# A change to a kernel

A Trainium2 kernel in raw Bass. Each change is traced through the code before it is run; then its result is given, and at the end why.

## The inputs

From the reference program:

~~~python
D_MODEL = 1024
BATCH = 1
SEQ = 128
DEPTH = 1
DEC_BATCH = 1
DEC_SEQ = 256
PAST_LEN = 128
GRID_W = 64
ATTN_HEADS = 8
KV_HEADS = 2
HEAD_DIM = 64
ATTN_WIDTH = ATTN_HEADS * HEAD_DIM
KV_WIDTH = KV_HEADS * HEAD_DIM
ROPE_THETA = 10000.0
Q_BLOCK = 128
GLA_HEADS = 4
GLA_DK = 64
GLA_DV = 128
GLA_K_WIDTH = GLA_HEADS * GLA_DK
GLA_V_WIDTH = GLA_HEADS * GLA_DV
GLA_GATE_RANK = 16
GLA_TAU = 16.0
GLA_CHUNK = 64
N_BRANCHES = 2
IN_WIDTHS = (ATTN_WIDTH, KV_WIDTH, KV_WIDTH, GLA_K_WIDTH, GLA_K_WIDTH, GLA_V_WIDTH, GLA_V_WIDTH,
             2 * GLA_GATE_RANK, N_BRANCHES * D_MODEL)
IN_TOTAL = (ATTN_WIDTH + 2 * KV_WIDTH + 2 * GLA_K_WIDTH + 2 * GLA_V_WIDTH
            + 2 * GLA_GATE_RANK + N_BRANCHES * D_MODEL)
N_GROUPS = 4
EXPERTS_PER_GROUP = 8
N_EXPERTS = N_GROUPS * EXPERTS_PER_GROUP
D_EXPERT = 256
TOP_K_INNER = 2
DEEPNORM_ALPHA = (2.0 * DEPTH) ** 0.25
DEEPNORM_BETA = (8.0 * DEPTH) ** -0.25
LN_EPS = 1e-6
RMS_EPS = 1e-6
~~~

The reference program's inputs, by name, type and shape:

~~~text
x_prompt: float32 [1, 128, 1024]
x_sample: float32 [1, 256, 1024]
cache_k: float32 [1, 1, 128, 2, 64]
cache_v: float32 [1, 1, 128, 2, 64]
state_gla_fwd: float32 [1, 1, 4, 64, 128]
state_gla_bwd: float32 [1, 1, 4, 64, 128]
c: float32 [1, 1024]
c_ctx: float32 [1024]
w_ada: float32 [1, 1024, 6144]
b_ada: float32 [1, 6144]
w_in: float32 [1, 1024, 4384]
q_norm: float32 [1, 64]
k_norm: float32 [1, 64]
gla_w_gate: float32 [1, 2, 16, 256]
gla_b_gate: float32 [1, 2, 256]
gla_norm: float32 [1, 128]
w_br_attn: float32 [1, 512, 1024]
w_br_gla: float32 [1, 512, 1024]
w_out: float32 [1, 1024, 1024]
ln1_g: float32 [1, 1024]
ln1_b: float32 [1, 1024]
router_group_w: float32 [1, 1024, 4]
router_group_b: float32 [1, 4]
router_expert_w: float32 [1, 1024, 32]
router_expert_b: float32 [1, 32]
exp_w_gate: float32 [1, 32, 1024, 256]
exp_w_up: float32 [1, 32, 1024, 256]
exp_w_down: float32 [1, 32, 256, 1024]
ln2_g: float32 [1, 1024]
ln2_b: float32 [1, 1024]
~~~

## The kernel

This version passes the check below. Parts that the changes do not touch are left out, as marked.

~~~python
import numpy as np
from contextlib import ExitStack
import concourse.bass as bass
from concourse import mybir
fp32 = mybir.dt.float32
u32 = mybir.dt.uint32
ALU = mybir.AluOpType
ACT = mybir.ActivationFunctionType
AX = mybir.AxisListType
P = 128
D = 1024
KT = D // P
N_LAT, N_CTX, N_PAST = 256, 128, 128
LAT_TILES, TILES = N_LAT // P, (N_LAT + N_CTX) // P
CTX = TILES - 1
TOKENS = TILES * P
HALF = 512
HEADS, KV, HD = 8, 2, 64
GH, DK, DV = 4, 64, 128
PAIRS = GH // 2
CHUNK = 64
RANK = 16
GROUPS, EPG, NE, DE = 4, 8, 32, 256
TOPK = 2
SLOT_ROWS = 64
ROUNDS = TOKENS // SLOT_ROWS
ALPHA = 2.0 ** 0.25
EPS = 1e-6
TAU = 16.0
BIG = 1.0e30
IN_WIDTHS = (HEADS * HD, KV * HD, KV * HD, GH * DK, GH * DK, GH * DV, GH * DV, 2 * RANK, 2 * D)
OFF = [0]
for _w in IN_WIDTHS:
    OFF.append(OFF[-1] + _w)
KVL = 2 * KV * HD + 2 * RANK
CONSTS = dict(ident=P, incl_f=P, incl_b=P, excl_f=P, excl_b=P, before=P, ones=P,
              chunks=2, selcol=2, ropeC=LAT_TILES * HD, ropeS=LAT_TILES * HD,
              iota=NE, iota_rows=P, ids=TOPK * TILES * 2, unused=2 * NE, mhalf=8)
EMPTY = 4096.0
CAT = {}
# ... lines 41 to 44 left out
NCONST = _at
LAST = 2
CHECK = 28
SERIAL = 29
def constants():
    c = np.zeros((P, NCONST + TOKENS), np.float32)
    def put(name, a):
        a = np.asarray(a, np.float32).reshape(P, -1)
        c[:, CAT[name]:CAT[name] + a.shape[1]] = a
# ... lines 54 to 88 left out
WEIGHTS = ([("ada", 0)]
           + [(x, 0) for x in ("kvl", "gqk", "vg", "q", "rg")] + [("mg", n) for n in range(4)]
           + [("br", n) for n in range(2)])
MGC = 4
PROJ = [(x, n, i) for x, n in WEIGHTS if x in ("kvl", "gqk", "vg", "q", "rg") for i in range(TILES)] \
    + [("mg", n, c) for n in range(4) for c in range(MGC)]
FIRST_MG = 5 * TILES
HEAD_JOBS = [(i, h) for i in (2, 0, 1) for j in range(HEADS // KV) for h in (j, j + HEADS // KV)]
AFTER = {j: [] for j in range(len(PROJ))}
# ... lines 98 to 112 left out
LAG = 2
PAIRED = HEADS // KV
ATT_ORDER = {2: 1, 0: 2, 1: 3}
# ... lines 116 to 132 left out
SIG_JOB = FIRST_MG + 12
SIG_BULK = (slice(0, 4), slice(8, 12), slice(4, 8), slice(12, 13))
SIG_READY = [2] * 4 + [4, 5, 6, 7]
STEPS = [x for j in range(len(PROJ)) for x in AFTER[j]]
FILL_START = 6
FILL_NORM, FILL_ROUTER, FILL_RANK, FILL_GATHER = 4, 5, 2, 4
class Banks:
    def __init__(self, ring, banks, full, read, jobs, uses, known=None):
        self.at = dict(known or {})
        for n, job in enumerate(jobs):
            b = ring[n % len(ring)]
            self.at[job] = (banks[b], full[b], read[b], uses[b])
            uses[b] += 1
    def bank(self, *job):
        return self.at[job][0]
    def claim(self, pe, *job):
        bank, _, read, k = self.at[job]
        if k:
            pe.wait_ge(read, k)
        return bank
    def filled(self, ins, *job):
        ins.then_inc(self.at[job][1], 1)
    def wait_full(self, eng, *job):
        bank, full, _, k = self.at[job]
        eng.wait_ge(full, k + 1)
        return bank
    def was_read(self, ins, *job):
        ins.then_inc(self.at[job][2], 1)
    def wait_read(self, eng, *job):
        eng.wait_ge(self.at[job][2], self.at[job][3] + 1)
HALVED = ("kvl", "gqk")
def first_jobs():
    jobs = {("modc", g): 7 for g in range(2)}
    jobs.update({("xT", 0, 0): 0, ("xT", 0, 1): 1, ("xT", 1, 0): 3, ("xT", 1, 1): 0, ("xT", 2, 0): 1, ("xT", 2, 1): 3})
    jobs.update({("ada", n): 2 for n in (0, 2, 1, 3, 4)})
    for kind, ring in zip(HALVED, ((4, 5, 6), (3, 0, 1))):
        jobs.update({("proj", kind, 0, i): ring[i] for i in range(TILES)})
    return jobs
# ... lines 171 to 183 left out
        elif kind in ("lr", "z", "kT", "qT", "gT", "pT", "score", "rows"):
# ... lines 185 to 188 left out
def main_jobs():
    jobs = []
    for j, x in enumerate(PROJ):
        jobs += [("proj",) + x for _ in range(x[0] not in HALVED)] + [step for step in AFTER[j] if step[0] == "ada" and step[1] > 4]
    jobs += [("br", c, m) for c in range(KT) for m in range(2)]
    jobs += [("wo", n, i) for i in range(TILES) for n in range(2)] + [("router",)]
    return jobs
def program(nc, T):
    ctx = ExitStack()
    with ctx:
        def sb(name, shape, dt=fp32):
            return ctx.enter_context(nc.sbuf_tensor(name, shape, dt))
        def sem(name):
            return ctx.enter_context(nc.semaphore(name))
        cst = sb("cst", [P, NCONST])
        def const(name, a=0, b=None):
            return cst[:, CAT[name] + a:CAT[name] + (CONSTS[name] if b is None else b)]
# ... lines 206 to 229 left out
        W = sb("W", [P, 2, KT * HALF])
        X = sb("X", [P, 24576])
# ... lines 232 to 235 left out
        def carve(*shape):
            n = int(np.prod(shape))
            a = X[:, at[0]:at[0] + n]
            at[0] += n
            assert at[0] <= 24576
            names = [f"x{k}" for k in range(len(shape))]
            if len(shape) > 1:
                a = a.rearrange(f"p ({' '.join(names)}) -> p {' '.join(names)}",
                                **dict(zip(names[1:], shape[1:])))
            return a
# ... lines 246 to 251 left out
        E = carve(3, 2, GH * DK)
# ... lines 253 to 256 left out
        A = carve(2, GH, P)
# ... lines 258 to 284 left out
        xr = lambda i: Y2[:, i, :]
# ... lines 286 to 291 left out
        SLOTW = 3 * KT * DE
        Wflat = W[:, :, :].rearrange("p a b -> p (a b)")
        eslot = [X[:, s * SLOTW:(s + 1) * SLOTW] for s in range(3)] + [Wflat[:, 0:SLOTW]]
        NSLOT = len(eslot)
        OVER = 2
        NY = 2
        KD = KT * DE
        def views(gate, up, down0, down1):
            return ([a.rearrange("p (k n) -> p k n", k=KT) for a in (gate, up)], [down0, down1])
        ebuf = [views(a[:, 0:KD], a[:, KD:2 * KD], a[:, 2 * KD:2 * KD + D], a[:, 2 * KD + D:3 * KD]) for a in eslot]
        PARTED = NSLOT + 1
# ... lines 303 to 306 left out
        NBUF = len(ebuf)
# ... lines 308 to 310 left out
        G = y0[:, 0:NSLOT * HALF].rearrange("p (b n) -> p b n", b=NSLOT)
# ... lines 312 to 353 left out
        h2_d = nc.dram_tensor("h2_rows", [TOKENS * 2, HALF], fp32).ap()
        mod_d = nc.dram_tensor("modulation_rows", [2, 8 * HALF], fp32).ap()
        yp_d = nc.dram_tensor("pair_rows", [TOPK * TOKENS * 2, HALF], fp32).ap()
        banks = [ctx.enter_context(nc.psum_tensor(f"bank{i}", [P, HALF], fp32)) for i in range(8)]
# ... lines 358 to 365 left out
        acc = [[banks[0], banks[3]], [banks[4], banks[7]], [banks[5], banks[2]]]
        S = {n: sem(n) for n in (
            "consts_in cond_in params_in states_in zeros_set cond_exp cond_silu x_normed pow_asked "
            "pow_done dve_step small_in kprepped qk_decayed at_masked intra_done gla_full gla_read "
            "negmax_ready q_ready pv_done gout_exp att_ready p_ready gated merged_ready mg_sig ln1_in h2_ready "
            "h2_stored exp_asked exp_done ln2_in both_ready rank_ready zeros_g lexp logg_ready "
            "onehot_ready tables_full idx_ready xTe_full xTe_ready gu_full silu_ready hid_ready hT_full "
            "hT_ready y_full y_ready moe_done ctx_out out_ready out_done table_step z_ready added "
            "settled mod_stored mod_in gate2_in slots_done round_done weights_asked weights_full "
            "w_step cleared zeros_y tok_in sel_ready alpha_ready acc_full gate_in up_in ctx_added").split()}
        x_in = [sem(f"x_in{i}") for i in range(TILES)]
        xr_in = [sem(f"xr_in{i}") for i in range(TILES)]
        fin_in = [sem(f"fin_in{i}") for i in range(TILES)]
        w_in = [sem(f"w_in{j}") for j in range(2)]
        w_free = [sem(f"w_free{j}") for j in range(2)]
        early_in = {n: sem(f"early_in{n}") for n in (1, 2, 3)}
        ada_in = [sem(f"ada_in{b}") for b in range(3)]
        half_in = {kind: sem(f"half_in_{kind}") for kind in HALVED}
        h_ready = [sem(f"h_ready{g}") for g in range(2)]
        wout_in = [sem(f"wout_in{j}") for j in range(2)]
        b_in = [sem(f"b_in{j}") for j in range(4)]
        ew_in = [sem(f"ew_in{j}") for j in range(len(ebuf))]
        ed_in = [sem(f"ed_in{j}") for j in range(len(ebuf))]
        O = {n: sem(f"over_{n}") for n in (
# ... lines 390 to 393 left out
        WJ = {w: j for j, w in enumerate(WEIGHTS)}
# ... lines 395 to 398 left out
        def bias_home(n):
            if n in (2, 3):
                return (og, tg)[n - 2], b_in[n], 16
            return abias[:, n % 2, :], b_in[n % 2], 16 * (n // 2 + 1 if n < 2 else n // 2)
        def stream(i):
            return 0 if i < LAT_TILES else 1
        block = ctx.enter_context(nc.Block())
        def load_part(eng, name, g, e, s, landed):
            src = T[name][0].rearrange("e (p k) n -> p e k n", k=KT)
            eng.dma_start(ebuf[s][0][g], pick(src, e)).then_inc(landed, 16)
        def load_gate_up(eng, e, s, landed):
            for g, name in enumerate(("exp_w_gate", "exp_w_up")):
                load_part(eng, name, g, e, s, landed)
        def load_down(eng, e, s, landed):
            if s == PARTED:
                for h in range(2):
                    eng.dma_start(ebuf[s][1][h], T["exp_w_down"][0, e].rearrange("(p h) n -> h p n", h=2)[h]).then_inc(landed, 16)
                return
            both_halves = whole[s][:, 2 * KD:3 * KD].rearrange("p (h n) -> p h n", h=2)
            src = T["exp_w_down"][0].rearrange("e (p h) n -> p e h n", h=2)
            eng.dma_start(both_halves, pick(src, e)).then_inc(landed, 16)
        def down_target(n):
            return (32 if n % NBUF == PARTED else 16) * (n // NBUF + 1)
        def pick(src, e):
            a = src[:, e:e + 1] if isinstance(e, int) else src[:, bass.ds(e, 1)]
            names = "a b c d"[0:2 * (len(a.shape) - 2) - 1]
            return a.rearrange(f"p e {names} -> p (e {names.split()[0]}) {' '.join(names.split()[1:])}")
        SENT = NE - LAST
        def settle(eng):
            eng.sem_inc(S["settled"], 1)
        def overflow(eng, again):
            eng.wait_ge(S["rank_ready"], 1)
            most = eng.value_load(maxu[0:1, 0:1], min_val=0, max_val=TOKENS)
            with eng.If(most > SLOT_ROWS):
                with eng.Fori(1, ROUNDS) as r:
                    with eng.If(r * SLOT_ROWS < most):
                        again(r)
        @block.sync
        def _(sp):
            sp.dma_start(cst[:, :], T["consts"][:, 0:NCONST]).then_inc(S["consts_in"], 16)
            def small_loads():
# ... lines 440 to 456 left out
                for d, src in enumerate((T["state_gla_fwd"], T["state_gla_bwd"])):
                    for hh in range(2):
                        sp.dma_start(Sl[hh * DK:(hh + 1) * DK, d, :, hh * DV:(hh + 1) * DV],
                                      src[0, 0].rearrange("(a b) d e -> b d a e", b=2)[hh]).then_inc(S["states_in"], 16)
            wi = T["w_in"][0].rearrange("(k p) n -> p k n", p=P)
            wa = T["w_ada"][0].rearrange("(p k) n -> p k n", k=KT)
            for i in range(TILES):
                src = T["x_sample"][0, i * P:(i + 1) * P, :] if i < LAT_TILES else T["x_prompt"][0]
                sp.dma_start(x[:, i, :], src).then_inc(x_in[i], 16)
            def load_early(n):
                sp.dma_start(early[n].rearrange("p (k n) -> p k n", k=KT), wa[:, :, n * HALF:(n + 1) * HALF])\
                    .then_inc(early_in[n], 16)
            def load_half(kind, g, landed):
                buf = W[:, WJ[kind, 0] % 2, :]
                ks = slice(4 * g, 4 * g + 4)
                if kind == "kvl":
                    w = buf[:, 0:KT * KVL].rearrange("p (k n) -> p k n", k=KT)
                    sp.dma_start(w[:, ks, 0:2 * KV * HD], wi[:, ks, OFF[1]:OFF[3]]).then_inc(landed, 16)
                    sp.dma_start(w[:, ks, 2 * KV * HD:KVL], wi[:, ks, OFF[7]:OFF[8]]).then_inc(landed, 16)
                else:
                    w = buf.rearrange("p (k n) -> p k n", k=KT)
                    sp.dma_start(w[:, ks, :], wi[:, ks, OFF[3]:OFF[3] + HALF]).then_inc(landed, 16)
            for j, (kind, n) in enumerate(WEIGHTS):
                buf = W[:, j % 2, :]
# ... lines 481 to 528 left out
            load_down(sp, 4, 4, ed_in[4])
            sp.wait_ge(S["h2_stored"], 16 * TILES)
            side.wait_full(sp, "hT", TILES - 1, 1)
            load_part(sp, "exp_w_up", 1, PARTED, PARTED, ew_in[PARTED])
            def refill_down(n):
                if n >= NBUF:
                    sp.wait_ge(S["y_full"], n - NBUF + 1)
                load_down(sp, n, n % NBUF, ed_in[n % NBUF])
            for n in range(NBUF, NE):
                if n == SERIAL + 1:
                    refill_down(SERIAL)
                sp.wait_ge(S["gu_full"], n - NBUF + 1)
                if n < NE - 1:
                    load_gate_up(sp, n, n % NBUF, ew_in[n % NBUF])
                else:
                    load_part(sp, "exp_w_gate", 0, n, n % NBUF, S["gate_in"])
                    load_part(sp, "exp_w_up", 1, n, n % NBUF, S["up_in"])
                if n == NBUF:
                    sp.dma_start(tokr, T["consts"][:, NCONST:]).then_inc(S["tok_in"], 16)
                refill_down(n - 1 if n <= SERIAL else n)
            def again(r):
                sp.wait_ge(S["round_done"], r)
                settle(sp)
                with sp.Fori(0, NE) as it:
                    sp.wait_ge(O["turn"], (r - 1) * NE + it + 1)
                    settle(sp)
                    load_gate_up(sp, it, OVER, O["w_in"])
                    load_down(sp, it, OVER, O["d_in"])
            overflow(sp, again)
# ... lines 558 to 571 left out
        def _(pool):
# ... lines 573 to 579 left out
            def power(n):
                asked[0] += 1
                pool.wait_ge(S["pow_asked"], asked[0])
                nc.gpsimd.tensor_tensor(rstd[:, 0:n], ss[:, 0:n], const("mhalf", 0, n), ALU.pow)\
                    .then_inc(S["pow_done"], 1)
# ... lines 585 to 620 left out
            def gather_rows(n):
                pool.indirect_dma_start(G[:, n % NSLOT, :], None, h2_d,
                                        bass.IndirectOffsetOnAxis(ap=gidx[:, n:n + 1], axis=0),
                                        bounds_check=2 * TOKENS - 1, oob_is_err=False).then_inc(g_in[n % NSLOT], 16)
            def scatter_rows(n, landed):
                pool.indirect_dma_start(yp_d, bass.IndirectOffsetOnAxis(ap=sidx[:, n:n + 1], axis=0),
                                        Yo[:, n % NY, :], None,
                                        bounds_check=2 * TOPK * TOKENS - 1, oob_is_err=False)\
                    .then_inc(landed, 16)
# ... lines 630 to 678 left out
            nc.gpsimd.tensor_tensor(fin(CTX, 0), fin(CTX, 0), fin(CTX, 1), ALU.add).then_inc(S["ctx_added"], 1)
# ... lines 680 to 682 left out
        def _(dve):
            V = nc.vector
            steps = [0]
            told = {}
            def step(ins):
                steps[0] += 1
                ins.then_inc(S["dve_step"], 1)
                dve.wait_ge(S["dve_step"], steps[0])
            def tell(ins, name):
                told[name] = told.get(name, 0) + 1
                ins.then_inc(S[name], 1)
                dve.wait_ge(S[name], told[name])
            powers = [0]
            def ask_power(out, in_, scale, shift):
                powers[0] += 1
                V.tensor_scalar(out, in_, scale, shift, ALU.mult, ALU.add).then_inc(S["pow_asked"], 1)
            def power(out, in_, scale, shift):
                ask_power(out, in_, scale, shift)
                dve.wait_ge(S["pow_done"], powers[0])
            def norm(src, dst):
                for g in range(2):
                    step(V.bn_stats(stats[:, g, :], src[:, g * HALF:(g + 1) * HALF]))
                step(V.bn_aggr(mv[:, :], stats[:, :, :].rearrange("p a b -> p (a b)")))
                power(ss[:, 0:1], mv[:, 1:2], 1.0, EPS)
                return V.tensor_scalar(dst, src, mv[:, 0:1], rstd[:, 0:1], ALU.subtract, ALU.mult)
            def half_stats(src, g):
                return V.bn_stats(stats[:, g, :], src[:, g * HALF:(g + 1) * HALF])
# ... lines 710 to 724 left out
            def per_head(src, h):
                return src.rearrange("p (h d) -> p h d", h=h)
            def rms(src, h, w, scale, shift, gain):
                n = h * w
                step(V.tensor_tensor(t1[:, 0:n], src, src, ALU.mult))
                step(V.tensor_reduce(ss[:, 0:h], per_head(t1[:, 0:n], h), AX.X, ALU.add))
                power(ss[:, 0:h], ss[:, 0:h], scale, shift)
                step(V.tensor_tensor(per_head(src, h), per_head(src, h),
                                     rstd[:, 0:h].unsqueeze(2).to_broadcast([P, h, w]), ALU.mult))
                return V.tensor_tensor(per_head(src, h), per_head(src, h),
                                       gain.unsqueeze(1).to_broadcast([P, h, w]), ALU.mult)
            def rope(src, h, i):
                n, w4 = h * HD, HD // 4
                C = const("ropeC", i * HD, (i + 1) * HD).unsqueeze(1).to_broadcast([P, h, HD])
                sn = const("ropeS", i * HD, (i + 1) * HD).rearrange("p (a b c) -> p a b c", a=2, b=2)
                step(V.tensor_tensor(per_head(t1[:, 0:n], h), per_head(src, h), C, ALU.mult))
                v = src.rearrange("p (h a b c) -> p h a b c", h=h, a=2, b=2)
                o = t2[:, 0:n].rearrange("p (h a b c) -> p h a b c", h=h, a=2, b=2)
                for b in range(2):
                    step(V.tensor_tensor(o[:, :, :, b, :], v[:, :, :, 1 - b, :],
                                         sn[:, :, b, :].unsqueeze(1).to_broadcast([P, h, 2, w4]), ALU.mult))
                step(V.tensor_tensor(t1[:, 0:n], t1[:, 0:n], t2[:, 0:n], ALU.add))
            def modulation(n):
                bank = main.wait_full(dve, "ada", n)
                bias, landed, target = bias_home(n)
                dve.wait_ge(landed, target)
                if n == 11:
                    dve.wait_ge(S["mod_stored"], 16 * 4)
                ins = V.tensor_tensor(part[:, n % 4, :], bank[:, :], bias, ALU.add)
                main.was_read(ins, "ada", n)
# ... lines 755 to 761 left out
            def normed(i):
                dve.wait_ge(x_in[i], 16)
                tell(norm(x[:, i, :], x[:, i, :]), "x_normed")
# ... lines 765 to 788 left out
            def block_rows(hh):
                return slice(hh * DK, (hh + 1) * DK)
# ... lines 791 to 927 left out
                tell(V.tensor_tensor(mT[:, :, c, :], by_tile[0], by_tile[1], ALU.add), "merged_ready")
            for i in range(TILES):
                for n in range(2):
                    cols = slice(n * HALF, (n + 1) * HALF)
                    dve.wait_ge(S["mod_in"], 16 * 6)
                    bank = main.wait_full(dve, "wo", n, i)
                    ins = V.tensor_tensor(x1(i)[:, cols], bank[:, :], g1b[:, stream(i), cols], ALU.mult)
                    main.was_read(ins, "wo", n, i)
                    main.wait_read(dve, "wo", n, i)
                    dve.wait_ge(xr_in[i], 16)
                    step(V.scalar_tensor_tensor(x1(i)[:, cols], xr(i)[:, cols], ALPHA, x1(i)[:, cols],
                                                ALU.mult, ALU.add))
                    step(half_stats(x1(i), n))
                dve.wait_ge(S["ln1_in"], 32)
                step(norm_affine(x1(i), x1(i), ln1(0), ln1(1), have_stats=True))
                normed = PTr[:, 0:2, :].rearrange("p a n -> p (a n)")
                tell(norm_affine(x1(i), normed, sc2b[:, stream(i), :], sh2b[:, stream(i), :], halves=h2_halves(i)),
                     "h2_ready")
            bank = main.wait_full(dve, "router")
# ... lines 947 to 951 left out
            def wide(a, n):
                return a.unsqueeze(2).to_broadcast([P, TILES, n])
            def ramp(n):
                return const("iota", 0, n).unsqueeze(1).to_broadcast([P, TILES, n])
            def first_of(values, best, tmp, out, n):
                step(V.tensor_tensor(tmp, values, wide(best, n), ALU.is_equal))
                step(V.scalar_tensor_tensor(tmp, tmp, -64.0, ramp(n), ALU.mult, ALU.add))
                step(V.tensor_reduce(rv[:, 7, :], tmp, AX.X, ALU.min))
                step(V.tensor_tensor(out, tmp, wide(rv[:, 7, :], n), ALU.is_equal))
# ... lines 961 to 991 left out
            def tables(r):
# ... lines 993 to 1000 left out
                V.tensor_copy(back[:, :], banks[4][:, 0:NE]).then_inc(ready, 1)
                V.tensor_scalar(rkj, rkj, -float(SLOT_ROWS), None, ALU.add).then_inc(S["table_step"], 1)
                dve.wait_ge(S["table_step"], r + 1)
                if not isinstance(r, int):
                    row_weights(r)
            def row_weights(r):
                lat, ctx = (wl, wc) if isinstance(r, int) else (wlo, wco)
                V.tensor_scalar(ctx[:, :], banks[4][:, NE:2 * NE], 2.0 * N_LAT, None, ALU.is_ge).then_inc(S["w_step"], 1)
                dve.wait_ge(S["w_step"], 3 * r + 1)
                V.tensor_tensor(ctx[:, :], ctx[:, :], banks[4][:, 2 * NE:3 * NE], ALU.mult).then_inc(S["w_step"], 1)
                dve.wait_ge(S["w_step"], 3 * r + 2)
                V.tensor_tensor(lat[:, :], banks[4][:, 2 * NE:3 * NE], ctx[:, :], ALU.subtract).then_inc(S["w_step"], 1)
                dve.wait_ge(S["w_step"], 3 * r + 3)
            tables(0)
            step(V.tensor_copy(gf[:, :], banks[4][:, NE:2 * NE]))
# ... lines 1016 to 1029 left out
            def gate_times_up(n):
                dve.wait_ge(S["silu_ready"], n + 1)
                V.tensor_tensor(hid, sg, gub[n % 2][:, P:2 * P], ALU.mult).then_inc(S["hid_ready"], 1)
            def hidden(n):
                dve.wait_ge(S["hT_full"], n + 1)
                V.tensor_copy(hidT, banks[1][:, 0:P]).then_inc(S["hT_ready"], 1)
            def gains(n):
                if n:
                    dve.wait_ge(S["y_ready"], n)
                step(V.tensor_scalar(gw, g2r[:, 0, :], wl[:, n:n + 1], None, ALU.mult))
                step(V.scalar_tensor_tensor(gw, g2r[:, 1, :], wc[:, n:n + 1], gw, ALU.mult, ALU.add))
            def evict(n):
                dve.wait_ge(S["y_full"], n + 1)
                if n < NY:
                    dve.wait_ge(S["cleared"], 16 * LAST)
                else:
                    dve.wait_ge(scattered[n % NY], (n // NY) * 16)
                V.tensor_tensor(Yo[:, n % NY, :], banks[6][:, :], gw, ALU.mult).then_inc(S["y_ready"], 1)
            def add_pair(i):
                dve.wait_ge(fin_in[i], 32)
                V.tensor_tensor(fin(i, 0), fin(i, 0), fin(i, 1), ALU.add).then_inc(S["added"], 1)
            def experts(r):
                dve.wait_ge(S["y_ready"], CHECK)
                tables(r)
                settle(dve)
                with dve.Fori(0, NE) as it:
# ... lines 1056 to 1058 left out
                    dve.wait_ge(O["gw_step"], 4 * n + 2)
                    V.tensor_scalar(gw, g2r[:, 0, :], wnow[:, 0:1], None, ALU.mult).then_inc(O["gw_step"], 1)
                    dve.wait_ge(O["gw_step"], 4 * n + 3)
                    V.scalar_tensor_tensor(gw, g2r[:, 1, :], wnow[:, 1:2], gw, ALU.mult, ALU.add)\
# ... lines 1063 to 1067 left out
                    dve.wait_ge(O["gw_step"], 4 * n + 4)
                    dve.wait_ge(O["y_full"], n + 1)
                    settle(dve)
                    V.tensor_tensor(Yoo, banks[6][:, :], gw, ALU.mult).then_inc(O["y_ready"], 1)
                    dve.wait_ge(O["y_ready"], n + 1)
                    settle(dve)
            dve.wait_ge(S["gate2_in"], 16 * 4)
            gate_times_up(0)
            for n in range(NE):
                if n == CHECK:
                    overflow(dve, experts)
                hidden(n)
                if n < SERIAL and n + 1 < NE:
                    gate_times_up(n + 1)
                gains(n)
                if n == NE - 1:
                    add_pair(0)
                evict(n)
                if n >= SERIAL and n + 1 < NE:
                    gate_times_up(n + 1)
                if n == NBUF:
                    dve.wait_ge(S["tok_in"], 16)
                    for e in range(LAST):
                        ins = V.tensor_scalar(sel[e], tokr, gf[:, SENT + e:SENT + e + 1], None, ALU.is_equal)
                    ins.then_inc(S["sel_ready"], 1)
                    V.tensor_scalar(alphaI, ident, ALPHA, None, ALU.mult).then_inc(S["alpha_ready"], 1)
            add_pair(1)
            dve.wait_ge(S["ln2_in"], 32)
            for i in range(TILES):
                f = fin(i, 0)
                dve.wait_ge(S["acc_full"], i + 1)
                for h in range(2):
                    ins = V.bn_stats(stats[:, h, :], acc[i][h][:, :])
# ... lines 1101 to 1117 left out
        def _(act):
            A_ = nc.scalar.activation
# ... lines 1120 to 1122 left out
            def bias_rows(n):
                bias, landed, _ = bias_home(n)
                act.dma_start(bias[0:2, :], T["b_ada"][0:1, n * HALF:(n + 1) * HALF].to_broadcast([2, HALF]))\
                    .then_inc(landed, 16)
            def ada_half(h):
                n, ks = 4 + h // 2, slice(4 * (h % 2), 4 * (h % 2) + 4)
                act.dma_start(ada_ring[h % 3].rearrange("p (k n) -> p k n", k=4),
                              T["w_ada"][0].rearrange("(p k) n -> p k n", k=KT)[:, ks, n * HALF:(n + 1) * HALF])\
                    .then_inc(ada_in[h % 3], 16)
# ... lines 1132 to 1135 left out
            def x_columns(i):
                for g in range(2):
                    bank = side.wait_full(act, "xT", i, g)
                    side.was_read(A_(hT[:, i, 4 * g:4 * g + 4, :].rearrange("p k t -> p (k t)"), bank[:, :], ACT.Copy),
                                  "xT", i, g)
# ... lines 1141 to 1149 left out
            def evict_projection(j):
                kind, n, i = PROJ[j]
                bank = main.wait_full(act, "proj", kind, n, i)
                dst = {"kvl": lambda: kvl[:, i, :], "gqk": lambda: gqk[:, i].rearrange("p a b -> p (a b)"),
                       "vg": lambda: vg[:, i, :], "q": lambda: q[:, i, :], "rg": lambda: rg[:, i, :],
                       "mg": lambda: mgs[:, MGC * n + i, :]}[kind]()
                ins = A_(dst, bank[:, 0:dst.shape[1]], ACT.Sigmoid if j > SIG_JOB else ACT.Copy)
                main.was_read(ins, "proj", kind, n, i)
                if j > SIG_JOB:
                    main.wait_read(act, "proj", kind, n, i)
                    act.sem_inc(S["mg_sig"], 1)
# ... lines 1161 to 1247 left out
                        .then_inc(S["mod_in"], 16)
            for o in range(2):
                for st in range(2):
                    act.dma_start(g2r[o * SLOT_ROWS:(o + 1) * SLOT_ROWS, st, :],
                                  mod_d[st:st + 1, (6 + o) * HALF:(7 + o) * HALF].to_broadcast([SLOT_ROWS, HALF]))\
                        .then_inc(S["gate2_in"], 16)
            main.wait_full(act, "br", KT - 1, 1)
            for t in range(TILES):
                src = T["x_sample"][0, t * P:(t + 1) * P, :] if t < LAT_TILES else T["x_prompt"][0]
                act.dma_start(xr(t), src).then_inc(xr_in[t], 16)
            act.wait_ge(S["merged_ready"], KT)
            for j in range(2):
                act.dma_start(ln1(j), (T["ln1_g"], T["ln1_b"])[j].to_broadcast([P, D])).then_inc(S["ln1_in"], 16)
            for i in range(TILES):
                for g in range(2):
                    bank = side.wait_full(act, "hT", i, g)
                    side.was_read(A_(h2T[:, i, 4 * g:4 * g + 4, :].rearrange("p k t -> p (k t)"), bank[:, :], ACT.Copy),
                                  "hT", i, g)
            act.wait_ge(S["h2_ready"], TILES)
# ... lines 1267 to 1271 left out
            A_(rv[:, 3, :], rv[:, 3, :], ACT.Exp).then_inc(S["exp_done"], 1)
            def tokens(b, done):
                A_(xTe[:, b].rearrange("p k n -> p (k n)"), banks[0][:, :], ACT.Copy).then_inc(done, 1)
            def experts(r):
                with act.Fori(0, NE) as it:
                    n = (r - 1) * NE + it
                    act.wait_ge(O["xTe_full"], n + 1)
                    settle(act)
                    A_(xTo, banks[0][:, :], ACT.Copy).then_inc(O["xTe_ready"], 1)
                    act.wait_ge(O["gu_full"], n + 1)
                    settle(act)
                    A_(sgo, banks[5][:, 0:P], ACT.Silu).then_inc(O["silu_ready"], 1)
            act.wait_ge(S["xTe_full"], 1)
            tokens(0, S["xTe_ready"])
            for n in range(NE):
                act.wait_ge(S["gu_full"], n + 1)
                if n:
                    act.wait_ge(S["hid_ready"], n)
                A_(sg, gub[n % 2][:, 0:P], ACT.Silu).then_inc(S["silu_ready"], 1)
                if n + 1 < NE:
                    act.wait_ge(S["xTe_full"], n + 2)
                    tokens((n + 1) % 2, S["xTe_ready"])
                if n == CHECK:
                    overflow(act, experts)
            act.wait_ge(S["out_ready"], TILES + 1)
            act.dma_start(T["o_prompt"][0][:, HALF:D], fin(CTX, 0)[:, HALF:D]).then_inc(S["out_done"], 16)
        @block.tensor
        def _(pe):
            mm, tp = nc.tensor.matmul, nc.tensor.transpose
            def weights(*w):
                j = WJ[w]
                pe.wait_ge(w_in[j % 2], WCOUNT[w])
                return W[:, j % 2, :]
            def used(ins, *w):
                ins.then_inc(w_free[WJ[w] % 2], 1)
# ... lines 1307 to 1329 left out
            def columns(bank, at, n):
                main.wait_read(pe, "ada", n)
                for j in range(4):
                    ins = mm(bank[:, at + 2 * j:at + 2 * j + 2], part[:, n % 4, j * P:(j + 1) * P], const("selcol"),
                             start=True, stop=True)
                return ins
            def keep_busy(count):
                for _ in range(count):
                    mm(banks[6][:, :], ident, cst[:, 0:HALF], start=True, stop=True)
            def x_transposes(i):
                pe.wait_ge(S["x_normed"], i + 1)
                for g in range(2):
                    bank = side.claim(pe, "xT", i, g)
                    for j in range(4):
                        k = 4 * g + j
                        ins = tp(bank[:, j * P:(j + 1) * P], x[:, i, k * P:(k + 1) * P], ident)
                    side.filled(ins, "xT", i, g)
# ... lines 1347 to 1386 left out
            def project(kind, n, i):
                w = weights(kind, n)
                w = w.rearrange("p (k n) -> p k n", k=KT)
                bank = main.claim(pe, "proj", kind, n, i)
                for k in range(KT):
                    ins = mm(bank[:, :], hT[:, i, k, :], w[:, k, :], start=k == 0, stop=k == KT - 1)
                main.filled(ins, "proj", kind, n, i)
                if i == TILES - 1:
                    main.wait_full(pe, "proj", kind, n, i)
                    used(pe.nop(), kind, n)
            def project_gate(n, c):
                w = weights("mg", n).rearrange("p (k n) -> p k n", k=KT)
                bank = main.claim(pe, "proj", "mg", n, c)
                for k in range(KT):
                    ins = mm(bank[:, 0:TOKENS], w[:, k, c * P:(c + 1) * P], hT[:, :, k, :], start=k == 0, stop=k == KT - 1)
                main.filled(ins, "proj", "mg", n, c)
                if c == MGC - 1:
                    main.wait_full(pe, "proj", "mg", n, c)
                    used(pe.nop(), "mg", n)
            def intra(a):
                pe.wait_ge(S["at_masked"], 2 * a + 2)
                if a == 0:
                    main.wait_read(pe, "proj", "vg", 0, TILES - 1)
                for d in range(2):
                    for h in range(GH):
                        ins = mm(outb[a][:, h * DV:(h + 1) * DV], A[:, d, h, :], vg[:, a, h * DV:(h + 1) * DV],
                                 start=d == 0 and h == 0, stop=False, skip_group_check=True)
                ins.then_inc(S["intra_done"], 1)
# ... lines 1415 to 1445 left out
            def four(job, src):
                bank = side.claim(pe, *job)
                for j in range(4):
                    ins = tp(bank[:, j * P:(j + 1) * P], src(j), ident)
                side.filled(ins, *job)
# ... lines 1451 to 1579 left out
            def second_transposes(i):
                pe.wait_ge(S["h2_ready"], i + 1)
                for g in range(2):
                    four(("hT", i, g), lambda jj: h2_pick(i, 4 * g + jj))
# ... lines 1584 to 1612 left out
            def index_tables(r):
                mm(banks[4][:, 0:2 * NE], ident, const("unused"), start=True, stop=False)
                pe.wait_ge(S["onehot_ready"], r + 1)
                for j in range(TOPK * TILES):
                    ins = mm(banks[4][:, 0:2 * NE], Rk[j], idr[:, j].rearrange("p c n -> p (c n)"),
                             start=False, stop=j == TOPK * TILES - 1)
                if not isinstance(r, int):
                    ins = weight_table()
                ins.then_inc(S["tables_full"], 1)
            def weight_table():
                for j in range(TOPK * TILES):
                    ins = mm(banks[4][:, 2 * NE:3 * NE], Rk[j], idrw[:, j], start=j == 0, stop=j == TOPK * TILES - 1,
                             skip_group_check=True)
                return ins
            def tokens(rows, done):
                g = rows.rearrange("p (q c) -> p q c", c=4)
                for c in range(4):
                    ins = tp(banks[0][:, c * P:(c + 1) * P], g[:, :, c], ident)
                ins.then_inc(done, 1)
            def last_gate_up(bank, x_, w, done):
                wg, wu = ebuf[w][0]
                for landed, a, b, wx in ((S["gate_in"], 0, P, wg), (S["up_in"], P, 2 * P, wu)):
                    pe.wait_ge(landed, 16)
                    for k in range(KT):
                        h, c = k // 4, k % 4
                        for hh in range(2):
                            ins = mm(bank[hh * 64:hh * 64 + 64, a:b], x_[:, c, h * 64:h * 64 + 64],
                                     wx[:, k, hh::2], start=k == 0 and a == 0, stop=k == KT - 1,
                                     skip_group_check=True)
                ins.then_inc(done, 1)
            def gate_up(bank, x_, w, done):
                wg, wu = ebuf[w][0]
                for k in range(KT):
# ... lines 1646 to 1648 left out
                    else:
                        parts = [(0, P, lambda hh: wg[:, k, hh::2]),
                                 (P, 2 * P, lambda hh: wu[:, k, hh::2])]
                    for a, b, rhs in parts:
                        for hh in range(2):
                            ins = mm(bank[hh * 64:hh * 64 + 64, a:b], x_[:, c, h * 64:h * 64 + 64],
                                     rhs(hh), start=k == 0 and a == 0, stop=k == KT - 1,
                                     skip_group_check=True)
                ins.then_inc(done, 1)
            def down(wd, done, hT_=None):
                hT_ = hidT if hT_ is None else hT_
                for hh in range(2):
                    for o in range(2):
                        ins = mm(banks[6][o * 64:o * 64 + 64, :], hT_[:, hh * 64:hh * 64 + 64],
                                 wd[hh][:, o * HALF:(o + 1) * HALF], start=hh == 0, stop=hh == 1,
                                 skip_group_check=True)
                ins.then_inc(done, 1)
            def next_tokens(n):
                pe.wait_ge(g_in[n % NSLOT], (n // NSLOT + 1) * 16)
                if n:
                    pe.wait_ge(S["xTe_ready"], n)
                tokens(G[:, n % NSLOT, :], S["xTe_full"])
            def next_gate_up(n):
                if n < NE - 1:
                    pe.wait_ge(ew_in[n % NBUF], (n // NBUF + 1) * 32)
                pe.wait_ge(S["xTe_ready"], n + 1)
                if n >= 2:
                    pe.wait_ge(S["hid_ready"], n - 1)
                work = gate_up if n < NE - 1 else last_gate_up
                work(gub[n % 2], xTe[:, n % 2], n % NBUF, S["gu_full"])
            def hidden(n):
                pe.wait_ge(S["hid_ready"], n + 1)
                if n:
                    pe.wait_ge(S["hT_ready"], n)
                tp(banks[1][:, 0:P], hid, ident).then_inc(S["hT_full"], 1)
            def next_down(n):
                pe.wait_ge(ed_in[n % NBUF], down_target(n))
                pe.wait_ge(S["hT_ready"], n + 1)
                if n:
                    pe.wait_ge(S["y_ready"], n)
                down(ebuf[n % NBUF][1], S["y_full"])
            def residual(i, h):
                mm(acc[i][h][:, :], alphaI, x1(i)[:, h * HALF:(h + 1) * HALF], start=True, stop=False,
                   skip_group_check=True)
            def add_rows(e, i, h):
                half = slice(h * SLOT_ROWS, (h + 1) * SLOT_ROWS)
                return mm(acc[i][h][:, :], sel[e][half, i * P:(i + 1) * P], Yo[half, (SENT + e) % NY, :],
                          start=False, stop=e == LAST - 1, skip_group_check=True)
            def experts(r):
                pe.wait_ge(S["xTe_ready"], CHECK + 2)
                pe.wait_ge(S["hid_ready"], CHECK + 1)
                pe.wait_ge(S["hT_ready"], CHECK)
                pe.wait_ge(S["y_ready"], CHECK)
                index_tables(r)
                settle(pe)
                with pe.Fori(0, NE) as it:
                    done = (r - 1) * NE + it + 1
                    pe.wait_ge(O["g_in"], 16 * done)
                    settle(pe)
                    tokens(Go, O["xTe_full"])
                    pe.wait_ge(O["w_in"], 32 * done)
                    settle(pe)
                    pe.wait_ge(O["xTe_ready"], done)
                    settle(pe)
                    gate_up(banks[5], xTo.rearrange("p (k n) -> p k n", k=4), OVER, O["gu_full"])
                    pe.wait_ge(O["hid_ready"], done)
                    settle(pe)
                    tp(banks[1][:, 0:P], hido, ident).then_inc(O["hT_full"], 1)
                    pe.wait_ge(O["hT_ready"], done)
                    settle(pe)
                    pe.wait_ge(O["d_in"], 16 * done)
                    settle(pe)
                    down(ebuf[OVER][1], O["y_full"], hidTo)
                    pe.wait_ge(O["y_ready"], done)
                    settle(pe)
            index_tables(0)
# ... lines 1725 to 1728 left out
            pe.wait_ge(S["weights_asked"], 1)
            weight_table().then_inc(S["weights_full"], 1)
            side.wait_read(pe, "rank")
            side.wait_read(pe, "count")
            for n in range(NE):
                if n == CHECK:
                    overflow(pe, experts)
                    pe.nop().then_inc(S["slots_done"], 1)
                    pe.wait_ge(S["sel_ready"], 1)
                    pe.wait_ge(S["alpha_ready"], 1)
                    residual(0, 1)
                if n < SERIAL:
                    next_gate_up(n + 1)
                if n == NE - 1:
                    pe.wait_ge(S["y_ready"], NE - 1)
                    for h in range(2):
                        add_rows(0, 0, h)
                hidden(n)
                if n + 2 < NE:
                    next_tokens(n + 2)
                if n == CHECK:
                    residual(1, 0)
                elif n == CHECK + 1:
                    residual(1, 1)
                elif n == SENT:
                    pe.wait_ge(S["xTe_ready"], NE)
                    residual(0, 0)
                elif n == SENT + 1:
                    residual(2, 1)
                next_down(n)
                if n >= SERIAL and n + 1 < NE:
                    next_gate_up(n + 1)
            for i in range(TILES):
                if i == TILES - 1:
                    residual(2, 0)
                if i:
                    for h in range(2):
                        add_rows(0, i, h)
                if i < TILES - 1:
                    pe.wait_ge(S["added"], i + 1)
                else:
                    pe.wait_ge(S["ctx_added"], 1)
                for h in range(2):
                    mm(acc[i][h][:, :], ident, fin(i, 0)[:, h * HALF:(h + 1) * HALF], start=False, stop=False,
                       skip_group_check=True)
                if i == 0:
                    pe.wait_ge(S["y_ready"], NE)
                for h in range(2):
                    ins = add_rows(1, i, h)
                ins.then_inc(S["acc_full"], 1)
_INS = ["x_prompt", "x_sample", "cache_k", "cache_v", "state_gla_fwd", "state_gla_bwd", "c", "c_ctx", "w_ada",
        "b_ada", "w_in", "q_norm", "k_norm", "gla_w_gate", "gla_b_gate", "gla_norm", "w_br_attn", "w_br_gla",
        "w_out", "ln1_g", "ln1_b", "router_group_w", "router_group_b", "router_expert_w", "router_expert_b",
        "exp_w_gate", "exp_w_up", "exp_w_down", "ln2_g", "ln2_b"]
_OUTS = [("o_prompt", (1, N_CTX, D)), ("o_sample", (1, N_LAT, D)), ("o_k", (1, 1, N_CTX, KV, HD)),
         ("o_v", (1, 1, N_CTX, KV, HD)), ("o_sf", (1, 1, GH, DK, DV)), ("o_sb", (1, 1, GH, DK, DV))]
def kernel(**inputs):
    import concourse.bacc as _bacc
    from concourse.bass_utils import run_bass_kernel_spmd as _run
    nc = _bacc.Bacc("TRN2", target_bir_lowering=False, num_devices=1)
    arrays = {n: np.ascontiguousarray(inputs[n]) for n in _INS}
    arrays["consts"] = constants()
    tensors = {n: nc.dram_tensor(n, a.shape, fp32, kind="ExternalInput").ap() for n, a in arrays.items()}
    for n, shape in _OUTS:
        tensors[n] = nc.dram_tensor(n, shape, fp32, kind="ExternalOutput").ap()
    program(nc, tensors)
    r = _run(nc, [arrays], core_ids=[0])
    return tuple(r.results[0][n] for n, _ in _OUTS)
~~~

## The check

Each version is built for the chip and then run in the instruction-level simulator with its race detector on. The run must end, and the outputs must be finite and agree with the reference within bounds. A version can fail by a data race, a semaphore race, a deadlock, NaN or inf, wrong values, a read of memory that it has not written, or a refusal by the build. The simulator fills memory that was never written with NaN and refuses most reads of bytes that still belong to an earlier tile.

## Change 1, to the kernel above

~~~diff
--- before.py
+++ after.py
@@ -372,9 +372,8 @@
             "onehot_ready tables_full idx_ready xTe_full xTe_ready gu_full silu_ready hid_ready hT_full "
             "hT_ready y_full y_ready moe_done ctx_out out_ready out_done table_step z_ready added "
             "settled mod_stored mod_in gate2_in slots_done round_done weights_asked weights_full "
-            "w_step cleared zeros_y tok_in sel_ready alpha_ready acc_full gate_in up_in ctx_added").split()}
+            "w_step cleared zeros_y tok_in sel_ready alpha_ready acc_full gate_in up_in down_in ctx_added").split()}
         x_in = [sem(f"x_in{i}") for i in range(TILES)]
-        xr_in = [sem(f"xr_in{i}") for i in range(TILES)]
         fin_in = [sem(f"fin_in{i}") for i in range(TILES)]
         w_in = [sem(f"w_in{j}") for j in range(2)]
         w_free = [sem(f"w_free{j}") for j in range(2)]
@@ -535,8 +534,8 @@
                     sp.wait_ge(S["y_full"], n - NBUF + 1)
                 load_down(sp, n, n % NBUF, ed_in[n % NBUF])
             for n in range(NBUF, NE):
-                if n == SERIAL + 1:
-                    refill_down(SERIAL)
+                if n == NE - 2:
+                    refill_down(NE - 3)
                 sp.wait_ge(S["gu_full"], n - NBUF + 1)
                 if n < NE - 1:
                     load_gate_up(sp, n, n % NBUF, ew_in[n % NBUF])
@@ -545,7 +544,12 @@
                     load_part(sp, "exp_w_up", 1, n, n % NBUF, S["up_in"])
                 if n == NBUF:
                     sp.dma_start(tokr, T["consts"][:, NCONST:]).then_inc(S["tok_in"], 16)
-                refill_down(n - 1 if n <= SERIAL else n)
+                if n != NE - 2:
+                    refill_down(n - 1)
+            sp.wait_ge(S["y_full"], NE - NBUF)
+            last_down = T["exp_w_down"][0, NE - 1].rearrange("(p h) n -> h p n", h=2)
+            for hh, landed in enumerate((ed_in[(NE - 1) % NBUF], S["down_in"])):
+                sp.dma_start(ebuf[(NE - 1) % NBUF][1][hh], last_down[hh]).then_inc(landed, 16)
             def again(r):
                 sp.wait_ge(S["round_done"], r)
                 settle(sp)
@@ -934,7 +938,7 @@
                     ins = V.tensor_tensor(x1(i)[:, cols], bank[:, :], g1b[:, stream(i), cols], ALU.mult)
                     main.was_read(ins, "wo", n, i)
                     main.wait_read(dve, "wo", n, i)
-                    dve.wait_ge(xr_in[i], 16)
+                    dve.wait_ge(x_in[i], 32)
                     step(V.scalar_tensor_tensor(x1(i)[:, cols], xr(i)[:, cols], ALPHA, x1(i)[:, cols],
                                                 ALU.mult, ALU.add))
                     step(half_stats(x1(i), n))
@@ -1077,13 +1081,13 @@
                 if n == CHECK:
                     overflow(dve, experts)
                 hidden(n)
-                if n < SERIAL and n + 1 < NE:
+                if n != SERIAL and n + 1 < NE:
                     gate_times_up(n + 1)
                 gains(n)
                 if n == NE - 1:
                     add_pair(0)
                 evict(n)
-                if n >= SERIAL and n + 1 < NE:
+                if n == SERIAL:
                     gate_times_up(n + 1)
                 if n == NBUF:
                     dve.wait_ge(S["tok_in"], 16)
@@ -1254,7 +1258,7 @@
             main.wait_full(act, "br", KT - 1, 1)
             for t in range(TILES):
                 src = T["x_sample"][0, t * P:(t + 1) * P, :] if t < LAT_TILES else T["x_prompt"][0]
-                act.dma_start(xr(t), src).then_inc(xr_in[t], 16)
+                act.dma_start(xr(t), src).then_inc(x_in[t], 16)
             act.wait_ge(S["merged_ready"], KT)
             for j in range(2):
                 act.dma_start(ln1(j), (T["ln1_g"], T["ln1_b"])[j].to_broadcast([P, D])).then_inc(S["ln1_in"], 16)
@@ -1655,9 +1659,11 @@
                                      rhs(hh), start=k == 0 and a == 0, stop=k == KT - 1,
                                      skip_group_check=True)
                 ins.then_inc(done, 1)
-            def down(wd, done, hT_=None):
+            def down(wd, done, hT_=None, second=None):
                 hT_ = hidT if hT_ is None else hT_
                 for hh in range(2):
+                    if hh and second is not None:
+                        pe.wait_ge(second, 16)
                     for o in range(2):
                         ins = mm(banks[6][o * 64:o * 64 + 64, :], hT_[:, hh * 64:hh * 64 + 64],
                                  wd[hh][:, o * HALF:(o + 1) * HALF], start=hh == 0, stop=hh == 1,
@@ -1686,7 +1692,7 @@
                 pe.wait_ge(S["hT_ready"], n + 1)
                 if n:
                     pe.wait_ge(S["y_ready"], n)
-                down(ebuf[n % NBUF][1], S["y_full"])
+                down(ebuf[n % NBUF][1], S["y_full"], second=S["down_in"] if n == NE - 1 else None)
             def residual(i, h):
                 mm(acc[i][h][:, :], alphaI, x1(i)[:, h * HALF:(h + 1) * HALF], start=True, stop=False,
                    skip_group_check=True)
@@ -1735,33 +1741,31 @@
                     overflow(pe, experts)
                     pe.nop().then_inc(S["slots_done"], 1)
                     pe.wait_ge(S["sel_ready"], 1)
-                    pe.wait_ge(S["alpha_ready"], 1)
-                    residual(0, 1)
-                if n < SERIAL:
+                if n != SERIAL and n + 1 < NE:
                     next_gate_up(n + 1)
-                if n == NE - 1:
-                    pe.wait_ge(S["y_ready"], NE - 1)
-                    for h in range(2):
-                        add_rows(0, 0, h)
                 hidden(n)
                 if n + 2 < NE:
                     next_tokens(n + 2)
-                if n == CHECK:
+                if n == CHECK - 4:
+                    pe.wait_ge(S["alpha_ready"], 1)
+                    residual(0, 1)
+                elif n == CHECK - 3:
+                    residual(1, 1)
+                elif n == CHECK:
                     residual(1, 0)
-                elif n == CHECK + 1:
-                    residual(1, 1)
-                elif n == SENT:
+                next_down(n)
+                if n == SERIAL:
                     pe.wait_ge(S["xTe_ready"], NE)
                     residual(0, 0)
-                elif n == SENT + 1:
-                    residual(2, 1)
-                next_down(n)
-                if n >= SERIAL and n + 1 < NE:
                     next_gate_up(n + 1)
+            for h in range(2):
+                add_rows(0, 0, h)
+            residual(2, 0)
+            residual(2, 1)
+            for h in range(2):
+                add_rows(0, 1, h)
             for i in range(TILES):
                 if i == TILES - 1:
-                    residual(2, 0)
-                if i:
                     for h in range(2):
                         add_rows(0, i, h)
                 if i < TILES - 1:
~~~

### Trace

1. The diff, hunk by hunk.
- Semaphores: `down_in` added, the list `xr_in` removed.
- sync loop: at n = `NE - 2` = 30, `refill_down(29)` goes first; `refill_down(n - 1)` runs for every other n. After the loop, expert 31's down weights load as two halves, on `ed_in[(NE - 1) % NBUF]` and `down_in`.
- vector, `wo` stage: waits `x_in[i]` at 32 instead of `xr_in[i]` at 16.
- vector, expert loop: `gate_times_up(n + 1)` is early for all n except `SERIAL` = 29, where it follows `evict`.
- scalar: the `xr(t)` loads increment `x_in[t]`.
- tensor: `down` takes `second`, waited before the second half; `next_down` passes `down_in` at n = 31.
- tensor, expert loop: residuals move. (0,1) goes to n = 24, (1,1) to 25, (1,0) stays at 28, (0,0) goes to the end of n = 29, and (2,0), (2,1) go after the loop. `next_gate_up(n + 1)` is early except at 29. `add_rows` for e = 0 moves after the loop for tiles 0 and 1.

2. `xr_in` to `x_in`. The first 16 on `x_in[i]` comes from the sync load of `x`, and `normed` waits `dve.wait_ge(x_in[i], 16)`. Could the second increment satisfy that first wait? The scalar queue issues the second load only after `main.wait_full(act, "br", KT - 1, 1)`, a matmul result far downstream of all `normed` calls. So 16 can only mean the first load, and 32 means both. Among the printed lines no other use of `xr_in` survives. Closed by that `br` wait.

3. Down refills in the sync loop. `PARTED` = 5, and the pre-loop loads name slots 4 and 5; `NBUF` is set in left-out lines, and 6 fits them. First trip n = 6: `gu_full` 1, load gate and up 6 into slot 0, then `refill_down(5)`, which has no `y_full` wait. Middle trip n = 20: `refill_down(19)` waits `y_full` 14. At n = 29: `refill_down(28)`. At n = 30: `refill_down(29)` waits `y_full` 24, then gate and up 30. At n = 31: gate and up on their own semaphores, then `refill_down(30)`, `y_full` 25. After the loop: `y_full` 26, then expert 31. Every expert from 5 to 31 is loaded exactly once.

4. Expert 31's halves. Slot 31 % 6 = 1, last used by expert 25, whose down matmuls give `y_full` 26, equal to `NE - NBUF`. The destination `ebuf[1][1][hh]` is [128, 1024], and `"(p h) n -> h p n"` with h = 2 yields [128, 1024] from 256 rows. `ed_in[1]` receives 16 for each of 1, 7, 13, 19, 25 and 31 (first half), which is 96; `down_target(31)` = 16 * 6 = 96. The second half is covered by `pe.wait_ge(second, 16)` before the hh = 1 matmuls. One semaphore covers each in-flight half, and the Trainium skill's DMA page says only the full 16 shows that all data landed. The reads are ordered.

5. Early residuals at n = 24 and 25. They write `acc[0][1]` = `banks[3]` and `acc[1][1]` = `banks[7]`. Do later experts or an overflow round write those? The printed expert stages use bank 0 (tokens), 1 (hidden), 6 (down), 4 (tables) and `gub`; overflow adds 5. `gub` is defined in left-out lines. In the starting kernel bank 3 already held a residual from n = 28 before gate-up 29, and bank 7 from n = 29 before gate-up 31, so neither can be a `gub` bank of those parities. `alphaI` is written at vector n = 6, and `pe.wait_ge(S["alpha_ready"], 1)` stands directly before the first residual. `residual(1, 0)` on bank 4 still follows the overflow call at 28.

6. `residual(0, 0)` at the end of n = 29. It overwrites `banks[0]`, the token transpose bank, so it is guarded by `pe.wait_ge(S["xTe_ready"], NE)`, that is, 32. Who supplies the 32nd increment? The scalar engine gives number 1 before its loop, and trip n gives number n + 2 by `tokens((n + 1) % 2, S["xTe_ready"])`. Number 32 is therefore issued in scalar trip 30.

7. Scalar trip 30 opens with `act.wait_ge(S["gu_full"], n + 1)`, value 31. How many gate-ups has the tensor queue issued when it meets the `xTe_ready` wait? `gate_up(0)` belongs before the loop, as trip 0 issues `next_gate_up(1)`; those pre-loop lines are left out. Trips 0 to 28 issue experts 1 to 29. Trip 29 skips the early call through `if n != SERIAL and n + 1 < NE`. The count is 30 (experts 0 to 29).

8. The 31st, `next_gate_up(30)`, is the last statement of the same `if n == SERIAL:` block, after the wait on 32 and `residual(0, 0)`. So the tensor queue waits for `xTe_ready` 32, which the scalar queue emits only after `gu_full` 31, which only the tensor instruction behind that wait emits. Queues do not pass a wait, so this is a closed cycle. Could overflow supply a count? Its rounds increment `O["xTe_ready"]` and `O["gu_full"]`, different semaphores. Could scalar trip 29 give more? It ends with token 30, number 31, leaving `xTe_ready` at 31.

9. Was the old order free of this? There, `next_gate_up(30)` ended trip 29 and the wait on 32 came in trip 30, before `next_down(30)`. `gu_full` could reach 31, scalar trip 30 could run, and token 31, transposed in trip 29, could be copied. The move to the far side of `next_gate_up(30)` breaks that.

10. What the others do then. The vector engine finishes `evict(29)` since `next_down(29)` precedes the wait, then stops in `gate_times_up(30)` at `silu_ready` 31, which needs scalar trip 30. Sync can finish its loads. Nothing clears the cycle.

11. Remaining places, briefly. Early `gate_times_up(31)` in vector trip 30 overwrites `hid` after `hidden(30)` has waited `hT_full` 31, so the transpose has read it. Tensor trip 30 issues `next_gate_up(31)` first, which the vector needs. Post-loop `add_rows(0, 0, h)` reads `Yo` slot 0 of expert 30 after `next_down(31)` waited `y_ready` 31. `residual(2, 0)` and `residual(2, 1)` follow `hidden(31)`, which waited `hid_ready` 32, so both gate-up results have been read. Each tile's residual comes before its `add_rows`. None of these adds a fault.

12. Weighing. The one fault found is certain on any schedule and independent of the data: tensor at `xTe_ready` 32, scalar at `gu_full` 31. No race or wrong value found comes ahead of it. The forecast is that the run stops in expert trip 29 with the engines waiting on each other.

Verdict before the run: it deadlocks (chance of passing: 2 in 100).

### Result

The version deadlocked.

~~~text
DeadlockException: Deadlock detected!
simulate(): machine quiescent with 17 timeline(s) still parked — deadlock:
  Core 0: ACT waits for PE, PE waits for ACT.
  The program has branches, so an instruction said to be still to come may never run.
  Core 0: ACT is stuck at I-2795 (EventSemaphore, just before kernel.py:1294): gu_full (Sem159) is 30 and must be >= 31. PE I-5460 (Matmult, kernel.py:1658) would add 1, but come
~~~

## Trying a fix

Steps 7 and 8 found this fault. The message's ACT wait, `gu_full` at 30 and short of 31, is scalar trip 30; the PE `Matmult` that would add 1 belongs to `next_gate_up(30)`, held behind the wait for `xTe_ready` 32. The message is cut after "but come".

~~~diff
--- before.py
+++ after.py
@@ -1756,7 +1756,7 @@
                 next_down(n)
                 if n == SERIAL:
+                    next_gate_up(n + 1)
                     pe.wait_ge(S["xTe_ready"], NE)
                     residual(0, 0)
-                    next_gate_up(n + 1)
             for h in range(2):
                 add_rows(0, 0, h)
~~~

`next_gate_up(30)` needs only `xTe_ready` 31 and `hid_ready` 29, both already obtainable. It raises `gu_full` to 31; token 31 was transposed in trip 29, so scalar trip 30 can supply `xTe_ready` 32. `residual(0, 0)` still overwrites bank 0 only after its last copy. The remaining risk is a fault in the moved residuals or split load, with `gub` in left-out lines, though the printed counts close. Chance of passing: 90 in 100.

The patched version passed the check.

The run confirms that the changed order closes the cycle and that the whole version passes; it was not run on a chip. It cures the fault and adds no wait. It gives up only the place of `residual(0, 0)` ahead of `next_gate_up(30)`. The forecast's "needs only" is false: `pe.wait_ge(ew_in[n % NBUF], (n // NBUF + 1) * 32)` must pass too. No run tested the other hunks alone.

## Why change 1 failed

The deciding rule comes from the code: no wait may stand ahead, on its own queue, of the instruction its increment depends on. In the starting kernel the wait stood at `SENT` = 30, after `next_gate_up(30)` had ended trip 29. A chip would hang too (not run): the Trainium skill's TensorE page keeps MATMULs in program order, and its hang page names unsatisfiable semaphore waits.

The trace in hindsight. The forecast of the trace was right. Step 8 decided it, on the counts of steps 6 and 7, and those hold.

Step 7 placed `gate_up(0)` in left-out lines; the printed `gu_full` of 30 settles that count. Step 3 says that `NBUF` is set in left-out lines, which is false: `NBUF = len(ebuf)` is printed. What is left out is how `ebuf` grows past the four entries printed, so the value 6 is still inferred. Step 5 inferred which banks `gub` cannot use, since its definition is left out. Neither bears on the cycle. The patched version's pass, with the moved residuals, the split down load and the `x_in` merge kept, agrees with steps 2 to 5 and 11.

To carry over. When a wait moves to the other side of an instruction on its queue, find which trip of the other engine emits the needed count, and check whether that trip first waits for an instruction that now stands behind the wait.
